# A change to a kernel

A Trainium2 kernel in Tile for eight cores. Each change is traced through the code before it is run; then its result is given, and at the end why.

## The inputs

From the reference program:

~~~python
D_MODEL = 1024
BATCH = 1
SEQ = 1024
DEPTH = 2
N_A = DEPTH // 2
N_B = DEPTH - N_A
HEAD_DIM = 64
MIX_WIDTH = D_MODEL
MEM_LEN = 256
MEM_HEADS = 4
MEM_WIDTH = MEM_HEADS * HEAD_DIM
MAIN_WIDTH = MIX_WIDTH - MEM_WIDTH
POOL_WINDOWS = (2, 4, 8, 16)
POOL_GROUPS = len(POOL_WINDOWS)
POOL_GROUP_DIM = MAIN_WIDTH // POOL_GROUPS
SWA_Q_HEADS = MAIN_WIDTH // HEAD_DIM
SWA_KV_HEADS = 4
SWA_GROUP = SWA_Q_HEADS // SWA_KV_HEADS
KV_WIDTH = 2 * SWA_KV_HEADS * HEAD_DIM
MEM_KV_WIDTH = 2 * MEM_WIDTH
WINDOW = 128
BLOCK = 128
D_FF = 4 * D_MODEL
EPS = 1e-6
kernel_name = "yoco_pool_swa_sink_hybrid"
_drawn_inputs = setup_float32
def setup_float32(seed: int = 0) -> dict:
    key = jax.random.key(0)
    ks = jax.random.split(key, 20)
    f32 = jnp.float32
    def nrm(k, shape, scale):
        return jax.random.normal(k, shape, f32) * scale
    def gain(k, shape):
        return 1.0 + 0.02 * jax.random.normal(k, shape, f32)
    return {
        "x": nrm(ks[0], (BATCH, SEQ, D_MODEL), 1.0),
        "mem": nrm(ks[1], (BATCH, MEM_LEN, D_MODEL), 1.0),
        "norm_mix": gain(ks[2], (DEPTH, D_MODEL)),
        "w_in": nrm(ks[3], (DEPTH, D_MODEL, MIX_WIDTH), D_MODEL ** -0.5),
        "pool_w": nrm(ks[4], (N_A, POOL_GROUPS, POOL_GROUP_DIM, POOL_GROUP_DIM), POOL_GROUP_DIM ** -0.5),
        "pool_scale": gain(ks[5], (N_A, MAIN_WIDTH)),
        "kv_norm": gain(ks[6], (D_MODEL,)),
        "w_kv": nrm(ks[7], (D_MODEL, KV_WIDTH), D_MODEL ** -0.5),
        "k_norm": gain(ks[8], (HEAD_DIM,)),
        "q_norm": gain(ks[9], (N_B, HEAD_DIM)),
        "sinks": nrm(ks[10], (N_B, SWA_Q_HEADS), 0.5),
        "mem_norm": gain(ks[11], (DEPTH, D_MODEL)),
        "w_mem_kv": nrm(ks[12], (DEPTH, D_MODEL, MEM_KV_WIDTH), D_MODEL ** -0.5),
        "mem_q_norm": gain(ks[13], (DEPTH, HEAD_DIM)),
        "mem_k_norm": gain(ks[14], (DEPTH, HEAD_DIM)),
        "w_out": nrm(ks[15], (DEPTH, MIX_WIDTH, D_MODEL), MIX_WIDTH ** -0.5),
        "norm_mlp": gain(ks[16], (DEPTH, D_MODEL)),
        "w_up": nrm(ks[17], (DEPTH, D_MODEL, D_FF), D_MODEL ** -0.5),
        "w_down": nrm(ks[18], (DEPTH, D_FF, D_MODEL), D_FF ** -0.5),
    }
def setup_float32(seed=0):
    import zlib
    import numpy as np
    out = dict(_drawn_inputs(seed))
    spreads = {}
    factors = {'norm_mix': 3.985,
     'pool_scale': 4.198,
     'kv_norm': 8.0,
     'k_norm': 8.0,
     'q_norm': 8.0,
     'sinks': 200.0,
     'mem_norm': 8.0,
     'mem_q_norm': 8.0,
     'mem_k_norm': 8.0,
     'norm_mlp': 2.696}
    for name, (base, spread) in spreads.items():
        noise = np.random.default_rng([zlib.crc32(name.encode()), seed]).standard_normal(out[name].shape)
        drawn = base * np.exp(spread * noise) if base else spread * noise
        out[name] = __import__('jax').numpy.asarray(drawn.astype(out[name].dtype))
    for name, factor in factors.items():
        out[name] = (out[name] * factor).astype(out[name].dtype)
    return out
def setup_inputs():
    return {k: jnp.asarray(v).astype(jnp.bfloat16) for k, v in setup_float32(0).items()}
~~~

## The kernel

This version passes the check below. Parts that the changes do not touch are left out, as marked.

~~~python
from contextlib import ExitStack
from concourse import bass, mybir
from concourse.libnrt import PhysicalAddress
from concourse.replica_groups import get_dma_mask_from_physical, logical_to_physical_core_id
F32 = mybir.dt.float32
F16 = mybir.dt.float16
BF = mybir.dt.bfloat16
ACT = mybir.ActivationFunctionType
OP = mybir.AluOpType
AX = mybir.AxisListType
EPS = 1e-6
NEG = -1.0e30
# ... lines 13 to 23 left out
def _body(tc, ins, outs, es):
    nc = tc.nc
    pe, dve, act, gp, sp = nc.tensor, nc.vector, nc.scalar, nc.gpsimd, nc.sync
    out = outs[0]
    cst = es.enter_context(tc.sbuf_pool(name="cst", bufs=1))
    wts = es.enter_context(tc.sbuf_pool(name="wts", bufs=1))
    per = es.enter_context(tc.sbuf_pool(name="per", bufs=1))
    wk = es.enter_context(tc.sbuf_pool(name="wk", bufs=2))
    ps = es.enter_context(tc.psum_pool(name="ps", bufs=2))
    def mm_ps(name):
        return ps.tile([128, 512], F32, name=name, tag="mm", bufs=6)
    def at_ps(name):
        return ps.tile([128, 512], F32, name=name, tag="mm", bufs=6)
    def tr_ps(name):
        return ps.tile([128, 8, 128], F16, name=name, tag="tr", bufs=2)
    pid = nc.partition_id()
# ... lines 40 to 48 stand in the diff
    wmk = [wts.tile([128, 8, 2, 128], BF, name="wmk0", tag="wmk0"), wts.tile([128, 8, 2, 128], BF, name="wmk1")]
    wo = [wts.tile([128, 4, 1024], BF, name="wo0", tag="wo"), None]
    wb = wts.tile([128, 4, 384], BF, name="wb")
    grow = cst.tile([32, 128], BF, name="grow")
    grow2 = cst.tile([70, 128], BF, name="grow2")
    G_MIX, G_MEM = (0, 8), (16, 24)
    G_MLP, G_KV, G_PS, G_MQ, G_MK, G_Q, G_K = (32, 40), 48, 56, 96, 98, 100, 101
# ... lines 56 to 69 stand in the diff
    gp.iota(par[:], [[0, 4], [1, 2]], base=0, channel_multiplier=0, allow_small_or_imprecise_dtypes=True)
    idc = cst.tile([128, 2], F32, name="idc")
    eps = cst.tile([128, 1], F32, name="eps")
    gp.memset(eps[:], EPS)
    ident = cst.tile([128, 128], F16, name="ident")
    gp.memset(ident[:], 1.0)
    gp.affine_select(out=ident[:], in_=ident[:], pattern=[[-1, 128]], compare_op=OP.is_equal, fill=0.0,
                     base=0, channel_multiplier=1)
    identb = cst.tile([128, 128], BF, name="identb")
    gp.tensor_copy(out=identb[:], in_=ident[:])
    gp.tensor_copy(out=idc[:, 0:1], in_=ids[:, bass.ds(pid, 1)])
    gp.tensor_copy(out=idc[:, 1:2], in_=par[:].rearrange("p a b -> p (a b)")[:, bass.ds(pid, 1)])
# ... lines 82 to 86 left out
    gp.dma_start(out=grow2[64:66, 0:64], in_=ins["mem_q_norm"][:, :])
    gp.dma_start(out=grow2[66:68, 0:64], in_=ins["mem_k_norm"][:, :])
    gp.dma_start(out=grow2[68:69, 0:64], in_=ins["q_norm"][:, :])
    gp.dma_start(out=grow2[69:70, 0:64], in_=ins["k_norm"][:].rearrange("(a c) -> a c", a=1))
    gp.dma_start(out=grow2[24:27, :], in_=ins["pool_scale"][0].rearrange("(c p) -> c p", p=128))
    gp.dma_start(out=grow2[0:16, :], in_=ins["norm_mlp"][:, :].rearrange("l (c p) -> (l c) p", p=128))
    gp.dma_start(out=grow2[16:24, :], in_=ins["kv_norm"][:].rearrange("(c p) -> c p", p=128))
    sink_raw = cst.tile([128, 6], BF, name="sink_raw")
    gp.dma_start(out=sink_raw[:], in_=ins["sinks"][0:1, :].to_broadcast([128, 6]))
# ... lines 96 to 99 left out
    gate = []
    def after(d, ins, why):
        tc.add_manual_dep(d.ins, ins.ins.name,
                          mybir.DependencyInfo(mybir.DependencyClass.Sync, mybir.DependencyReason.DATA), reason=why)
    def load(out_, in_):
        depth = ahead[0]
        d = sp.dma_start(out=out_, in_=in_)
        inflight.append(d)
        if gate:
            after(d, gate.pop(), "an exchange goes first")
        if len(inflight) > depth:
            after(d, inflight[-1 - depth], "bounded queue ahead of the exchanges")
# ... lines 112 to 123 left out
    def load_pair_cols(dst, src):
        v = src.rearrange("(c p) n -> p c n", p=128)
        for a in range(2):
            load(dst[:, :, a, :], v[:, :, bass.ds(t_ * 128 + 256 * a, 128)])
    def load_wo(l):
# ... lines 129 to 131 left out
        if l == 0:
            load(wo[l][:, 0:3, :], v[bass.ds(t_ * 384, 384), :].rearrange("(c p) n -> p c n", p=128))
        else:
            for a in range(2):
                load(wo[l][64 * a:64 * a + 64, 0:3, :], v[bass.ds(t_ * 384 + 192 * a, 192), :].rearrange("(c p) n -> p c n", p=64))
        load(wo[l][:, 3, :], v[bass.ds(t_ * 128 + 768, 128), :])
    wu = [[None] * 8, [None] * 8]
    wd = [[None] * 8, [None] * 8]
    def load_up(l, rng=range(8)):
        v = ins["w_up"][l].rearrange("(c p) n -> p c n", p=128)
        for i in rng:
# ... lines 143 to 152 stand in the diff
    load(wb[:, 0, 0:192], pw[0, 0:128, :])
    load(wb[0:64, 1, 0:192], pw[0, 128:192, :])
    load(wb[64:128, 2, 192:384], pw[1, 0:64, :])
# ... lines 156 to 162 stand in the diff
        i = slot[0]
        slot[0] += 1
        for arm in tc.SwitchCoreId([mybir.EngineType.Pool], n=128):
            L = arm.logical
            tgt = logical_to_physical_core_id(L - L % 8 + step(L % 8))
            pa = PhysicalAddress.from_phys(tgt)
            m = get_dma_mask_from_physical(arm.pa.phys, tgt)
            coll[0].remote_dma(dst, src, remote_sem=coll[0].sems[i], pid=pa.pnc, routing_id=pa.rid,
                          dma_engine_mask=m)
            inv = next(r for r in range(8) if step(r) == L % 8)
# ... lines 173 to 178 stand in the diff
        for arm in tc.SwitchCoreId([mybir.EngineType.Pool], n=128):
            L = arm.logical
            base, r = L - L % 8, L % 8
            tgt = logical_to_physical_core_id(base)
            pa = PhysicalAddress.from_phys(tgt)
            if r >= 2 and r % 2 == n:
                hs = slice(512 * n, 512 * n + 512)
                coll[0].remote_dma(gat[b][:, r // 2 - 1, hs], src[:, hs], remote_sem=coll[0].sems[i], pid=pa.pnc,
                                   routing_id=pa.rid, dma_engine_mask=get_dma_mask_from_physical(arm.pa.phys, tgt))
            if r == 0:
                tot = sum(get_dma_mask_from_physical(logical_to_physical_core_id(base + q), tgt).bit_count()
                          for q in range(2 + n, 8, 2))
                coll[0].wait_inc(coll[0].sems[i], tot, acquire=[gat[b][:, :, 512 * n:512 * n + 512]], expected_ns=2000)
# ... lines 192 to 205 left out
    def gb(base, n=128, cnt=8):
        return gcol(base, cnt).unsqueeze(2).to_broadcast([128, cnt, n])
    def small(name, n=1):
        return wk.tile([128, n], F32, name=name, tag=name, bufs=4)
    uid = [0]
    def keep(n=1):
        uid[0] += 1
        return cst.tile([128, n], F32, name=f"k{uid[0]}")
    class Stats:
# ... lines 215 to 225 left out
        def close(self, whole=False):
# ... lines 227 to 233 left out
        def need(self, *keys):
            n, ln = self.n, self.t["ln"]
            for key in keys:
                t = self.t[key] = keep()
                if key == "rs":
                    act.activation(out=t[0:n, :], in_=ln[0:n, :], func=ACT.Exp, scale=-0.5)
                elif key == "rs2":
                    act.activation(out=t[0:n, :], in_=ln[0:n, :], func=ACT.Exp, scale=-1.0)
                elif key == "nhl":
                    dve.tensor_scalar(out=t[0:n, :], in0=ln[0:n, :], scalar1=-0.5, scalar2=None, op0=OP.mult)
# ... lines 244 to 250 stand in the diff
    class Transposer:
        def __init__(self, src, n, idn):
            self.src, self.n, self.idn, self.tp = src, n, idn, [None, None]
        def pe(self, hf):
            n = self.n
            tp = self.tp[hf] = ps.tile([128, 4, 128], self.src.dtype, name="tp", tag="tr", bufs=2)
# ... lines 257 to 259 left out
        def evac(self, hf, dst, g0):
# ... lines 261 to 265 left out
    class KeyNorm:
        def __init__(self, kps, sts, col, dst):
            self.kps, self.sts, self.col, self.dst, self.n = kps, sts, col, dst, 128 * len(sts)
        def square(self):
            self.sq = wk.tile([128, 256], BF, name="ksq", tag="ksq")
            act.activation(out=self.sq[:, 0:self.n], in_=self.kps, func=ACT.Square)
        def mean(self):
            self.mp = mm_ps("ms_ps")
            for i, st in enumerate(self.sts):
                sl = slice(128 * i, 128 * i + 128)
                pe.matmul(self.mp[:, sl], bdo[:], self.sq[:, sl], start=True, stop=False)
                pe.matmul(self.mp[:, sl], onesb[:], st.t["dg"][:], start=False, stop=True)
        def rsqrt(self):
            n = self.n
            self.rk = wk.tile([128, 256], F32, name="rk", tag="rk")
            act.activation(out=self.rk[:, 0:n], in_=self.mp[:, 0:n], func=ACT.Ln)
            act.activation(out=self.rk[:, 0:n], in_=self.rk[:, 0:n], func=ACT.Exp, scale=-0.5)
        def apply(self):
            for a in range(2):
                pr = slice(64 * a, 64 * a + 64)
                dve.scalar_tensor_tensor(out=self.dst[pr, a, :], in0=self.kps[pr], scalar=kg[pr, self.col:self.col + 1],
                                         in1=self.rk[pr, 0:self.n], op0=OP.mult, op1=OP.mult)
    def halves(ap):
        return ap.rearrange("p (x y) -> p x y", y=64)[:, ::3, :]
    class Queries:
# ... lines 291 to 294 left out
        def square(self):
            n = 128 * self.nt
            self.sq = wk.tile([128, 512], BF, name="qsq", tag="qsq")
            act.activation(out=self.sq[:, 0:n], in_=self.qps[:, 0:n], func=ACT.Square)
        def mean(self):
            n = 128 * self.nt
            self.sp = mm_ps("st_ps")
            pe.matmul(self.sp[:, 0:n], bdo[:], self.sq[:, 0:n], start=True, stop=False)
            pe.matmul(self.sp[:, 0:n], onesb[:], self.st.t["dg"][:].unsqueeze(1).to_broadcast([128, self.nt, 128]),
                      start=False, stop=True)
        def rsqrt(self):
            n = 128 * self.nt
            self.rq = wk.tile([128, 512], F32, name="rq", tag="zr")
            act.activation(out=self.rq[:, 0:n], in_=self.sp[:, 0:n], func=ACT.Ln)
            act.activation(out=self.rq[:, 0:n], in_=self.rq[:, 0:n], func=ACT.Exp, scale=-0.5)
        def apply(self):
            n = 128 * self.nt
            self.qT = wk.tile([128, 512], F16, name="qT", tag="qT", bufs=3)
            dve.tensor_tensor(out=self.qT[:, 0:n], in0=self.qps[:, 0:n], in1=self.rq[:, 0:n], op=OP.mult)
    class Unit:
        def finish_p(self, other=None):
            dve.reciprocal(out=self.sm[:], in_=self.sm[:])
            for a, eng in ((1, other or dve), (0, dve)):
                eng.tensor_scalar(out=self.e[:, a, 0:256], in0=self.e[:, a, 0:256], scalar1=self.sm[:, a:a + 1],
                                  scalar2=None, op0=OP.mult)
        def turn(self):
            self.tp = ps.tile([128, 4, 128], F16, name="ptp", tag="tr", bufs=2)
            for a in range(2):
                for c in range(2):
                    pe.transpose(self.tp[:, 2 * a + c, :], self.e[:, a, 128 * c:128 * c + 128], ident[:])
        def turn_evac(self):
            self.pT = wk.tile([128, 4, 128], F16, name="pT", tag="pT", bufs=3)
            act.copy(out=self.pT[:], in_=self.tp[:])
        def pv(self):
            self.o = mm_ps("o_ps")
            for k in range(4):
                a, c = k // 2, k % 2
                pe.matmul(self.o[:, 0:128], self.values(c, a), self.pT[:, k, :], start=(k == 0), stop=(k == 3))
        def out(self):
            dve.tensor_copy(out=self.dst, in_=self.o[:, 0:128])
    class MemUnit(Unit):
        def __init__(self, l, q, tile_, dst):
            self.l, self.q, self.t, self.dst = l, q, tile_, dst
        def values(self, c, a):
            return mvp[self.l][:, c, 128 * a:128 * a + 128]
        def scores(self):
            self.s = mm_ps("s_ps")
            pe.matmul(self.s[:], self.q.qT[:, 128 * self.t:128 * self.t + 128],
                      mkp[self.l][:].rearrange("p a m -> p (a m)"), start=True, stop=True)
        def logits(self):
            self.s3 = self.s[:].rearrange("p (a m) -> p a m", a=2)
            self.nb = small("mnb", 2)
            dve.tensor_reduce(out=self.nb[:], in_=self.s3, axis=AX.X, op=OP.max, negate=True)
        def exps(self):
            self.e = wk.tile([128, 2, 260], F16, name="se", tag="se", bufs=3)
            self.sm = small("ssm", 2)
            for a in range(2):
                act.activation(out=self.e[:, a, 0:256], in_=self.s3[:, a, :], func=ACT.Exp, bias=self.nb[:, a:a + 1],
                               accum_out=self.sm[:, a:a + 1])
    sbt = [per.tile([128, 2, 260], F32, name=f"sbt{i}", tag=f"sb{i}") for i in range(3)]
    class SwaUnit(Unit):
# ... lines 356 to 367 stand in the diff
            self.ng = small("sng", 2)
            for a in range(2):
                dve.tensor_tensor_reduce(out=sb[:, a, 0:256].rearrange("p (k m) -> p k m", k=2), in0=s4[:, a],
                                         in1=bias[:, 2 * self.i + a], scale=-1.0,
                                         scalar=nsink[:, 3 * a + self.i:3 * a + self.i + 1],
                                         op0=OP.add, op1=OP.min, accum_out=self.ng[:, a:a + 1])
        def exps(self):
            sb = sbt[self.i]
            self.e = wk.tile([128, 2, 260], F16, name="se", tag="se", bufs=3)
            self.sm = small("ssm", 2)
            for a in range(2):
                act.activation(out=self.e[:, a, 0:257], in_=sb[:, a, 0:257], func=ACT.Exp, scale=-1.0,
                               bias=self.ng[:, a:a + 1], accum_out=self.sm[:, a:a + 1])
    h = [per.tile([128, 1024], F32, name=f"h{b}") for b in range(2)]
    h16 = [per.tile([128, 1024], F16, name=f"hh{b}") for b in range(2)]
    zT = [per.tile([128, 16, 128], BF, name=f"zT{b}", tag=f"z{b}") for b in range(2)]
    xT_ = [per.tile([128, 8, 128], F16, name=f"xTa{b}") for b in range(2)]
    xK_ = [per.tile([128, 8, 128], F16, name=f"xTk{b}", tag=f"xk{b}") for b in range(2)]
    aT_ = [per.tile([128, 4, 128], F16, name=f"aT{b}") for b in range(2)]
    HS = (slice(0, 512), slice(512, 1024))
    sent = {}
    def partial_steps(b, nk, lfn, rfn, key, base, exp_ns, scale=None, per_step=2, late=None):
        part = wk.tile([128, 1024], F16, name="part", tag="part")
        p = [None, None]
        def mms(n, k0):
            if k0 == 0:
                p[n] = mm_ps("po")
            for k in range(k0, min(k0 + per_step, nk)):
                pe.matmul(p[n][:], lfn(k), rfn(k, n), start=(k == 0), stop=(k == nk - 1))
            if k0 + per_step >= nk:
                hs = HS[n]
                ev = act.activation(out=part[:, hs], in_=p[n][:], func=ACT.Copy, scale=1.0 if scale is None else scale())
                sent[key, b, n] = ev
                xchg(recvs[key, b, n][:], part[:, hs], lambda r: r ^ 1, exp_ns)
                add = lambda: (gp if late == "pool" else dve).tensor_tensor(out=h[b][:, hs], in0=base[:, hs],
                                                                            in1=part[:, hs], op=OP.add)
                if late is None or late == "pool":
                    add()
                else:
                    late.append(add)
        return [lambda n=n, k0=k0: mms(n, k0) for n in range(2) for k0 in range(0, nk, per_step)]
    def sum16(b, key, n):
        dve.tensor_tensor(out=h16[b][:, HS[n]], in0=h[b][:, HS[n]], in1=recvs[key, b, n][:], op=OP.add)
    def sum32(b, key, n):
        gp.tensor_tensor(out=h[b][:, HS[n]], in0=h[b][:, HS[n]], in1=recvs[key, b, n][:], op=OP.add)
    def out_steps(l, b, base, per_step=2, late=None):
        return partial_steps(b, 4, lambda k: aT_[b][:, k, :], lambda k, n: wo[l][:, k, 512 * n:512 * n + 512], "o", base,
                             (3000, 1500)[l], per_step=per_step, late=late)
    mst = {}
    def mlp_in_steps(l, b):
        st, tr = Stats(), Transposer(h16[b], 128, ident)
        def turn(n):
            tr.pe(n)
            tr.evac(n, xT_[b], G_MLP[l])
            st.half(h16[b], n)
# ... lines 423 to 429 left out
    def up_steps(l, b):
        z = [None]
        def step(i, m):
# ... lines 433 to 437 left out
            if m == 3:
                zr = wk.tile([128, 512], F32, name="zr", tag="zr")
                act.activation(out=zr[:], in_=z[0][:], func=ACT.Relu)
                dve.tensor_tensor(out=zT[b][:, 4 * i:4 * i + 4, :].rearrange("p m t -> p (m t)"),
                                  in0=zr[:], in1=z[0][:], op=OP.mult)
# ... lines 443 to 449 stand in the diff
            f()
    def weave(main, fills):
        for i, f in enumerate(main):
            f()
            run(fills.get(i, []))
    hones = cst.tile([128, 2], BF, name="hones")
    gp.memset(hones[:], 0.0)
    gp.memset(hones[0:64, 0:1], 1.0 / 64)
    gp.memset(hones[64:128, 1:2], 1.0 / 64)
    bdo = cst.tile([128, 128], BF, name="bdo")
    gp.memset(bdo[:], 0.0)
    gp.memset(bdo[0:64, 0:64], 1.0 / 64)
    gp.memset(bdo[64:128, 64:128], 1.0 / 64)
    onesb = cst.tile([128, 128], BF, name="onesb")
    gp.memset(onesb[:], 1.0)
    mkp = [per.tile([128, 2, 256], F16, name=f"mkp{l}") for l in range(2)]
    mvp = [per.tile([128, 2, 256], F16, name=f"mvp{l}") for l in range(2)]
    for z in (mkp[0], mvp[0]):
        gp.memset(z[:], 0.0)
# ... lines 469 to 478 stand in the diff
    def mem_T(l, c):
        tr = Transposer(mem_sb[c], 128, identb)
        for hf in range(2):
            tr.pe(hf)
            tr.evac(hf, memT[l][:, :, 128 * c:128 * c + 128], G_MEM[l])
    def mem_kv_steps(l):
        kn = [None]
        def k():
            kp = mm_ps("mk_ps")
            proj_T(kp[:, 0:256], lambda c: wmk[l][:, c, 0, :], memT[l], slice(0, 256))
            kn[0] = KeyNorm(kp[:, 0:256], mem_st, l, mkp[l])
            kn[0].square()
        def v(mc):
            vp = mm_ps("mv_ps")
            for c in range(8):
                pe.matmul(vp[:, 0:128], memT[l][:, c, 128 * mc:128 * mc + 128], wmk[l][:, c, 1, :],
                          start=(c == 0), stop=(c == 7))
            act.activation(out=halves(mvp[l][:, mc, :]), in_=vp[:, 0:128].rearrange("p (a y) -> p a y", a=2),
                           func=ACT.Copy, scale=mem_st[mc]["rs"])
# ... lines 498 to 501 left out
    def x_T(src, n, st, dst):
        tr = Transposer(src, n, identb)
        for hf in range(2):
            tr.pe(hf)
            tr.evac(hf, dst, G_MIX[0])
    def in_proj0(dst, xT, n, st):
        up = mm_ps("u_ps")
        for c in range(8):
            pe.matmul(up[0:n, 0:384], xT[:, c, :], wi[0][:, c, :], start=(c == 0), stop=(c == 7))
        act.activation(out=dst[:], in_=up[0:n, 0:384], func=ACT.Copy, scale=st["rs"])
# ... lines 512 to 530 stand in the diff
        for oc, ks in enumerate(((0, 1), (0, 1, 2, 3), (2, 3))):
            for i, k in enumerate(ks):
                pe.matmul(mx[:, 128 * oc:128 * oc + 128], wb[:, k, 128 * oc:128 * oc + 128], dT[:, k, :],
                          start=(i == 0), stop=(i == len(ks) - 1))
        dve.tensor_tensor(out=aT_[b][:, 0:3, :], in0=mx[:, 0:384].rearrange("p (c t) -> p c t", c=3),
                          in1=gb(G_PS, 128, 3), op=OP.mult)
    def build_bias():
        btmp = wk.tile([128, 512], F32, name="btmp", tag="zr")
# ... lines 539 to 554 left out
    fm = cst.tile([128, 1], F32, name="fm")
    sfac = cst.tile([128, 1], F32, name="sfac")
    wj = cst.tile([128, 2], F32, name="wj")
    wm = cst.tile([128, 4], F32, name="wm")
    rwj = cst.tile([128, 2], F32, name="rwj")
    rz = cst.tile([128, 2], F32, name="rz")
    tmp2 = cst.tile([128, 48], F32, name="tmp2")
    band_t = wk.tile([128, 256], F32, name="band_t", tag="zr")
    dio = iot[:]
    iot2 = wk.tile([128, 128], F32, name="iot2", tag="zr")
    bands = (band_t[:, 0:128], band_t[:, 128:256])
    fz = cst.tile([128, 1], F32, name="fz")
# ... lines 567 to 574 stand in the diff
    dve.tensor_scalar(out=fz[:], in0=ng0[:], scalar1=-1.0, scalar2=1.0, op0=OP.mult, op1=OP.add)
    dve.tensor_scalar(out=fm[:], in0=ng0[:], scalar1=-NEG, scalar2=NEG, op0=OP.mult, op1=OP.add)
    dve.tensor_scalar(out=sfac[:], in0=tf[:], scalar1=15.0 / 16, scalar2=-1.0, op0=OP.mult, op1=OP.add)
# ... lines 578 to 594 stand in the diff
    def band_consts():
        for j in range(2):
            dve.scalar_tensor_tensor(out=bands[j], in0=dio, scalar=wj[:, j:j + 1], in1=ge0[:], op0=OP.is_lt, op1=OP.mult)
            dve.scalar_tensor_tensor(out=pow1[:, j, :], in0=bands[j], scalar=rwj[:, j:j + 1], in1=ident[:],
                                     op0=OP.mult, op1=OP.subtract)
    def band_edge():
        dve.reciprocal(out=cnt, in_=cnt)
        dve.tensor_copy(out=pow0[:, :, 16:128], in_=pow1[:, :, 16:128])
# ... lines 603 to 612 stand in the diff
    pe.transpose(gt_ps[:, 0:32], grow[:], identb[0:32, 0:32])
    dve.tensor_copy(out=gc1[:], in_=gt_ps[:, 0:32])
    for c in range(2):
        mem_T(0, c)
        x_T(xs[1 - c], 128, xst[1 - c], xT_[1 - c])
    for c in range(2):
        mem_st[c].full(mem_sb[c])
        mem_st[c].close(True)
        mem_st[c].need("rs", "dg")
# ... lines 622 to 628 stand in the diff
    mk = mem_kv_steps(0)
    mk[0]()
    band_consts()
    for b in (1, 0):
        q0[b] = Queries(1, xst[b])
        q0[b].proj(0, lambda c: wq[0][:, c, :], xT_[b])
        q0[b].square()
    mk[2]()
    gain_tables()
    mk[4]()
    for b in (1, 0):
        q0[b].mean()
        q0[b].rsqrt()
        q0[b].apply()
    m0 = {b: MemUnit(0, q0[b], 0, aT_[b][:, 3, :]) for b in (1, 0)}
# ... lines 644 to 649 stand in the diff
    m0[1].exps()
# ... lines 651 to 657 stand in the diff
    pool_d(1)
    m0[0].exps()
    m0[1].pv()
    m0[1].out()
    pool_mx(1)
    pool_d(0)
    m0[0].finish_p()
    m0[0].turn()
    m0[0].turn_evac()
    adds = []
# ... lines 668 to 675 left out
    gate.extend([sent["o", 1, 1]] * 2)
    load_up(0, range(4, 8))
    load_down(0)
    mi = mlp_in_steps(0, 1)
    mi[0]()
    op0[1]()
    mi[1]()
    mi[2]()
    mi[3]()
# ... lines 685 to 708 stand in the diff
            self.tr.pe(n)
            self.tr.evac(n, xK_[self.b], G_KV)
        def square(self, n):
            self.st.half(h16[self.b], n)
        def close(self):
            self.st.close()
            self.st.need("dg")
        def xT(self, n):
            self.tr.evac(n, xT_[self.b], G_MIX[1])
# ... lines 718 to 722 left out
        def v(self):
            self.vp = mm_ps("v_ps")
            for c in range(8):
                pe.matmul(self.vp[:, 0:128], xK_[self.b][:, c, :], wkv[:, c, 1, :], start=(c == 0), stop=(c == 7))
        def norm(self):
            self.kn.mean()
            self.kn.rsqrt()
        def apply(self):
            self.kn.apply()
# ... lines 732 to 739 stand in the diff
            j = (3, 0, 1, 2)[i]
# ... lines 741 to 841 stand in the diff
    final(0, 1)
    store(0)
~~~

## The check

Each version is built for the chip and then run in the instruction-level simulator with its race detector on. The run must end, and the outputs must be finite and agree with the reference within bounds. A version can fail by a data race, a semaphore race, a deadlock, NaN or inf, wrong values, a read of memory that it has not written, or a refusal by the build. The simulator fills memory that was never written with NaN and refuses most reads of bytes that still belong to an earlier tile. Tile gives a tile its slot at its first write; tiles of one tag take their slots in the order in which the code first writes them, while other ready work may be reordered; a deadlock over slots is found when the kernel is built.

## Change 1, to the kernel above

~~~diff
--- before.py
+++ after.py
@@ -40,9 +40,10 @@
     t_ = pid % 2
     g_ = pid // 2
     recvs = {(k, b, n): per.tile([128, 512], F16, name=f"rc_{k}{b}{n}") for k in "od" for b in (1, 0) for n in (0, 1)}
-    kvp = [per.tile([128, 512], F16, name=f"kvp{i}") for i in range(3)]
+    kvo = [per.tile([128, 512], F16, name=f"kvo{b}") for b in range(2)]
+    kvr = [per.tile([128, 512], F16, name=f"kvr{b}") for b in range(2)]
     gat = [per.tile([128, 3, 1024], BF, name=f"gat{b}") for b in range(2)]
-    NX = 21
+    NX = 22
     slot = [0]
     wi = [wts.tile([128, 8, 384], BF, name="wi0", tag="wi"), None]
     wq = [wts.tile([128, 8, 128], BF, name="wq0", tag="wq"), None]
@@ -56,14 +57,15 @@
     act.dma_start(out=grow[0:16, :], in_=ins["norm_mix"][:, :].rearrange("l (c p) -> (l c) p", p=128))
     act.dma_start(out=grow[16:32, :], in_=ins["mem_norm"][:, :].rearrange("l (c p) -> (l c) p", p=128))
     xs = [per.tile([128, 1024], BF, name=f"x{b}", tag=f"xk{b}") for b in range(2)]
-    xh = per.tile([16, 1024], BF, name="xh", tag="fin0")
+    xh = per.tile([32, 1024], BF, name="xh", tag="fin0")
     mem_sb = [per.tile([128, 1024], BF, name=f"mem{c}", tag=f"sb{c}") for c in range(2)]
     x = ins["x"]
     for c in range(2):
         act.dma_start(out=mem_sb[c][:], in_=ins["mem"][0, 128 * c:128 * c + 128, :])
     for b in (1, 0):
-        sp.dma_start(out=xs[b][:], in_=x[0, bass.ds(g_ * 256 + 128 * b, 128), :])
-    sp.dma_start(out=xh[:], in_=x[0, bass.ds((g_ * 256 + 1008) % 1024, 16), :])
+        sp.dma_start(out=xs[b][:], in_=x[0, bass.ds(g_ * 128 + 512 * (1 - b), 128), :])
+    sp.dma_start(out=xh[0:16, :], in_=x[0, bass.ds((g_ * 128 + 1008) % 1024, 16), :])
+    sp.dma_start(out=xh[16:32, :], in_=x[0, bass.ds(g_ * 128 + 496, 16), :])
     ids = cst.tile([128, 8], F32, name="ids")
     gp.iota(ids[:], [[1, 8]], base=0, channel_multiplier=0, allow_small_or_imprecise_dtypes=True)
     par = cst.tile([128, 4, 2], F32, name="par")
@@ -143,10 +145,10 @@
             wu[l][i] = wts.tile([128, 8, 256], BF, name=f"wu{l}_{i}", tag=f"wu{i}")
             load(wu[l][i][:], v[:, :, 256 * i:256 * i + 256])
     def load_down(l):
-        v = ins["w_down"][l].rearrange("(i c p) n -> i p c n", p=128, c=2)
+        v = ins["w_down"][l].rearrange("(i c p) (a n) -> a i p c n", p=128, c=4, a=2)
         for i in range(8):
-            wd[l][i] = wts.tile([128, 2, 1024], BF, name=f"wd{l}_{i}", tag=f"wd{i}")
-            load(wd[l][i][:], v[i])
+            wd[l][i] = wts.tile([128, 4, 512], BF, name=f"wd{l}_{i}", tag=f"wd{i}")
+            load(wd[l][i][:], v[i // 4, i % 4])
     load_pair_cols(wmk[0], ins["w_mem_kv"][0])
     load_wi(0)
     pw = ins["pool_w"][0]
@@ -156,7 +158,6 @@
     load(wb[:, 3, 192:384], pw[1, 64:192, :])
     load_wo(0)
     ahead[0] = 2
-    load_pair_cols(wmk[1], ins["w_mem_kv"][1])
     load_up(0, range(4))
     coll = []
     def xchg(dst, src, step, exp_ns=1500):
@@ -173,6 +174,23 @@
             frm = logical_to_physical_core_id(L - L % 8 + inv)
             coll[0].wait_inc(coll[0].sems[i], get_dma_mask_from_physical(frm, arm.pa.phys).bit_count(), acquire=[dst],
                         expected_ns=exp_ns)
+    def kv_send(b):
+        i = slot[0]
+        slot[0] += 1
+        for arm in tc.SwitchCoreId([mybir.EngineType.Pool], n=128):
+            L = arm.logical
+            base, r = L - L % 8, L % 8
+            if b == 1 or r < 6:
+                tgt = logical_to_physical_core_id(base + (r + 2) % 8)
+                pa = PhysicalAddress.from_phys(tgt)
+                dst = kvr[1] if b == 1 and r < 6 else kvr[0]
+                coll[0].remote_dma(dst[:], kvo[b][:], remote_sem=coll[0].sems[i], pid=pa.pnc, routing_id=pa.rid,
+                                   dma_engine_mask=get_dma_mask_from_physical(arm.pa.phys, tgt))
+            if b == 1 or r >= 2:
+                frm = logical_to_physical_core_id(base + (r + 6) % 8)
+                dst = kvr[1] if b == 1 and r >= 2 else kvr[0]
+                coll[0].wait_inc(coll[0].sems[i], get_dma_mask_from_physical(frm, arm.pa.phys).bit_count(),
+                                 acquire=[dst[:]], expected_ns=3000)
     def gather(b, n, src):
         i = slot[0]
         slot[0] += 1
@@ -244,7 +262,7 @@
                 elif key == "dg":
                     et = small("et")
                     dve.tensor_scalar(out=et[:], in0=self.t["ms"][:], scalar1=EPS, scalar2=EPS, op0=OP.add, op1=OP.mult)
-                    t = self.t[key] = wk.tile([128, 128], BF, name="dg", tag="dg", bufs=4)
+                    t = self.t[key] = wk.tile([128, 128], BF, name="dg", tag="dg", bufs=6)
                     dve.tensor_scalar(out=t[:], in0=ident[:], scalar1=et[:], scalar2=None, op0=OP.mult)
         def __getitem__(self, key):
             return self.t[key][0:self.n, :]
@@ -356,12 +374,15 @@
         def __init__(self, b, i, q, dst):
             self.b, self.i, self.q, self.dst = b, i, q, dst
         def values(self, c, a):
-            return kvp[self.b + c][:, 256 + 128 * a:384 + 128 * a]
+            return (kvr, kvo)[c][self.b][:, 256 + 128 * a:384 + 128 * a]
         def scores(self):
             self.s = mm_ps("s_ps")
-            for k in (1, 0) if self.b == 1 else (0, 1):
-                pe.matmul(self.s[:, 256 * k:256 * k + 256], self.q.qT[:, 128 * self.i:128 * self.i + 128],
-                          kvp[self.b + k][:, 0:256], start=True, stop=True)
+            b, qT = self.b, self.q.qT[:, 128 * self.i:128 * self.i + 128]
+            pe.matmul(self.s[:, 256:512], qT, kvo[b][:, 0:256], start=True, stop=True)
+            pe.matmul(self.s[:, 0:256], qT, kvr[b][:, 0:256], start=True, stop=(b == 0))
+            if b == 1:
+                pe.matmul(self.s[:, 0:256], onesb[0:1, :], fmr[:].unsqueeze(1).to_broadcast([1, 2, 128]),
+                          start=False, stop=True)
         def logits(self):
             s4 = self.s[:].rearrange("p (k a m) -> p a k m", k=2, a=2)
             sb = sbt[self.i]
@@ -443,7 +464,7 @@
         return [lambda i=i, m=m: step(i, m) for i in range(4) for m in range(4)]
     def down_steps(l, b, late=None):
         return partial_steps(b, 16, lambda k: zT[b][:, k, :],
-                             lambda k, n: wd[l][k // 2][:, k % 2, 512 * n:512 * n + 512], "d", h[b], (2500, 1500)[l],
+                             lambda k, n: wd[l][4 * n + k // 4][:, k % 4, :], "d", h[b], (2500, 1500)[l],
                              scale=lambda: mst[b]["rs2"], late=late)
     def run(steps):
         for f in steps:
@@ -469,10 +490,10 @@
     memT = [per.tile([128, 8, 256], F16, name=f"memT{l}", tag=f"mT{l}") for l in range(2)]
     mem_st = [Stats(), Stats()]
     xst = [Stats(), Stats()]
-    sth = Stats(16)
-    xhT = per.tile([128, 8, 16], F16, name="xhT")
+    sth = Stats(32)
+    xhT = per.tile([128, 8, 32], F16, name="xhT")
     u = [per.tile([128, 384], F16, name=f"u{b}") for b in range(2)]
-    uh = per.tile([16, 384], F16, name="uh")
+    uh = per.tile([32, 384], F16, name="uh")
     q0 = {}
     nsink = cst.tile([128, 6], F32, name="nsink")
     bias = cst.tile([128, 6, 2, 128], F32, name="bias")
@@ -512,19 +533,15 @@
     dT_, mx_ = {}, {}
     def pool_d(b):
         d = mm_ps("d_ps")
-        own = (pow0, pow1)[b]
+        own, prev = ((pow1, ppr1), (pow0, ppr0))[b]
         spec = ((0, 0, 0, 1), (128, 1, 0, 2), (384, 2, 1, 1))
         for col, ck, j0, nj in spec:
             dst = d[:, col:col + 128 * nj]
             pe.matmul(dst, u[b][:, 128 * ck:128 * ck + 128],
                       own[:, j0:j0 + nj, :].rearrange("p j t -> p (j t)"), start=True, stop=False)
-            if b == 1:
-                pe.matmul(dst, u[0][:, 128 * ck:128 * ck + 128],
-                          ppr1[:, j0:j0 + nj, :].rearrange("p j t -> p (j t)"), start=False, stop=True)
-            else:
-                pe.matmul(dst, uh[:, 128 * ck:128 * ck + 128],
-                          ppr0[:, j0:j0 + nj, :].rearrange("p j t -> p (j t)"), start=False, stop=True)
-        dT_[b] = wk.tile([128, 4, 128], F16, name="dT", tag="dT")
+            pe.matmul(dst, uh[:, 128 * ck:128 * ck + 128],
+                      prev[:, j0:j0 + nj, :].rearrange("p j t -> p (j t)"), start=False, stop=True)
+        dT_[b] = wk.tile([128, 4, 128], F16, name="dT", tag="pT", bufs=3)
         act.copy(out=dT_[b][:].rearrange("p s t -> p (s t)"), in_=d[:])
     def pool_mx(b):
         mx, dT = mm_ps("mx_ps"), dT_[b]
@@ -567,8 +584,9 @@
     cnt = tmp2[:, 0:32].rearrange("p (j t) -> p j t", j=2)
     pow1 = cst.tile([128, 2, 128], F16, name="pow1")
     pow0 = cst.tile([128, 2, 128], F16, name="pow0")
-    ppr1 = cst.tile([128, 2, 128], F16, name="ppr1")
-    ppr0 = cst.tile([16, 2, 128], F16, name="ppr0")
+    ppr1 = cst.tile([32, 2, 128], F16, name="ppr1")
+    ppr0 = cst.tile([32, 2, 128], F16, name="ppr0")
+    fmr = cst.tile([1, 128], BF, name="fmr")
     dve.tensor_copy(out=idf[:], in_=idc[:, 0:1])
     dve.tensor_copy(out=tf[:], in_=idc[:, 1:2])
     dve.tensor_scalar(out=ng0[:], in0=idf[:], scalar1=2.0, scalar2=None, op0=OP.is_ge)
@@ -578,17 +596,20 @@
     for j in range(2):
         dve.tensor_scalar(out=wj[:, j:j + 1], in0=tf[:], scalar1=6.0 * (j + 1), scalar2=2.0 * (j + 1),
                           op0=OP.mult, op1=OP.add)
-    dve.tensor_scalar(out=wm[:, 0:2], in0=wj[:], scalar1=-128.0, scalar2=None, op0=OP.add)
+    dve.tensor_scalar(out=wm[:, 0:2], in0=wj[:], scalar1=-32.0, scalar2=None, op0=OP.add)
     dve.tensor_scalar(out=wm[:, 2:4], in0=wj[:], scalar1=-16.0, scalar2=None, op0=OP.add)
     dve.reciprocal(out=rwj[:], in_=wj[:])
     dve.tensor_scalar(out=rz[:], in0=rwj[:], scalar1=ng0[:], scalar2=None, op0=OP.mult)
+    gp.memset(ppr0[:], 0.0)
+    gp.memset(fmr[:], 1.0)
+    gp.tensor_scalar(out=fmr[:], in0=fmr[:], scalar1=fm[0:1, :], scalar2=None, op0=OP.mult)
     ge0 = iot2
     gp.tensor_scalar(out=ge0[:], in0=dio, scalar1=0.0, scalar2=None, op0=OP.is_ge)
     for j in range(2):
         w1 = wj[:, j:j + 1]
-        gp.tensor_scalar(out=ppr1[:, j, :], in0=dio, scalar1=wm[:, j:j + 1], scalar2=rwj[:, j:j + 1],
+        gp.tensor_scalar(out=ppr1[:, j, :], in0=dio[0:32], scalar1=wm[0:32, j:j + 1], scalar2=rwj[0:32, j:j + 1],
                          op0=OP.is_lt, op1=OP.mult)
-        gp.tensor_scalar(out=ppr0[:, j, :], in0=dio[0:16], scalar1=wm[0:16, 2 + j:3 + j],
+        gp.tensor_scalar(out=ppr0[0:16, j, :], in0=dio[0:16], scalar1=wm[0:16, 2 + j:3 + j],
                          scalar2=rz[0:16, j:j + 1], op0=OP.is_lt, op1=OP.mult)
         gp.tensor_scalar(out=cnt[:, j], in0=tok1[:], scalar1=w1, scalar2=w1, op0=OP.min, op1=OP.subtract)
         gp.tensor_scalar(out=cnt[:, j], in0=cnt[:, j], scalar1=fz[:], scalar2=w1, op0=OP.mult, op1=OP.add)
@@ -603,10 +624,10 @@
         for j in range(2):
             dve.tensor_tensor(out=cnt[:, j], in0=cnt[:, j], in1=bands[j][:, 0:16], op=OP.mult)
             dve.tensor_tensor(out=pow0[:, j, 0:16], in0=cnt[:, j], in1=ident[:, 0:16], op=OP.subtract)
-    for z in (*gat, mkp[1], mvp[1]):
+    for z in (*gat, mkp[1], mvp[1], *kvr, *kvo):
         gp.memset(z[:], 0.0)
     coll.append(es.enter_context(tc.collective(
-        replica_groups=[list(range(8))], shared_outs=[*[r[:] for r in recvs.values()], kvp[0][:], *[q[:] for q in gat]],
+        replica_groups=[list(range(8))], shared_outs=[*[r[:] for r in recvs.values()], *[q[:] for q in kvr], *[q[:] for q in gat]],
         sems=NX)))
     es.enter_context(tc.manual_schedule(engines={mybir.EngineType.PE, mybir.EngineType.DVE, mybir.EngineType.Activation}))
     gt_ps = ps.tile([128, 128], BF, name="gt_ps", tag="tr", bufs=2)
@@ -622,7 +643,7 @@
         xst[1 - c].full(xs[1 - c])
         xst[1 - c].close(True)
         xst[1 - c].need("rs", "dg")
-    x_T(xh, 16, sth, xhT)
+    x_T(xh, 32, sth, xhT)
     sth.full(xh)
     sth.close(True)
     sth.need("rs")
@@ -644,6 +665,7 @@
     mk[1]()
     mk[3]()
     in_proj0(u[1], xT_[1], 128, xst[1])
+    in_proj0(uh, xhT, 32, sth)
     m0[1].scores()
     m0[0].scores()
     m0[1].logits()
@@ -651,7 +673,6 @@
     band_edge()
     m0[0].logits()
     in_proj0(u[0], xT_[0], 128, xst[0])
-    in_proj0(uh, xhT, 16, sth)
     m0[1].finish_p()
     m0[1].turn()
     m0[1].turn_evac()
@@ -685,24 +706,22 @@
     run(adds[2:])
     mi[4]()
     mi, mk = mlp_in_steps(0, 0), mem_kv_steps(1)
-    weave(up_steps(0, 1), {0: mi[0:1], 2: mi[1:3], 5: mi[3:], 6: [lambda: mem_T(1, 0)], 8: [lambda: mem_T(1, 1)],
-                           10: mk[0:1], 12: mk[1:2], 13: mk[2:3], 14: mk[3:4], 15: mk[4:]})
-    def late_consts():
-        dve.tensor_scalar(out=nsink[:], in0=sink_raw[:], scalar1=-1.0, scalar2=None, op0=OP.mult)
-        for z in (kvp[1], kvp[2]):
-            dve.memset(z[:], 0.0)
-        for i in range(3):
-            dve.tensor_copy(out=sbt[i][:, :, 256], in_=nsink[:].rearrange("p (a i) -> p i a", a=2)[:, i])
-    weave(up_steps(0, 0), {4: [late_consts], 8: [build_bias]})
     wkv = wts.tile([128, 8, 2, 128], BF, name="wkv", tag="wmk0")
     ahead[0] = 4
     load_pair_cols(wkv, ins["w_kv"])
     load_wi(1)
+    load_pair_cols(wmk[1], ins["w_mem_kv"][1])
     ahead[0] = 2
+    weave(up_steps(0, 1), {0: mi[0:1], 2: mi[1:3], 5: mi[3:], 8: [lambda: mem_T(1, 0)], 10: [lambda: mem_T(1, 1)]})
+    def late_consts():
+        dve.tensor_scalar(out=nsink[:], in0=sink_raw[:], scalar1=-1.0, scalar2=None, op0=OP.mult)
+        for i in range(3):
+            dve.tensor_copy(out=sbt[i][:, :, 256], in_=nsink[:].rearrange("p (a i) -> p i a", a=2)[:, i])
+    weave(down_steps(0, 1), {2: [late_consts], 4: [build_bias]})
     st1, q1 = [Stats(), Stats()], {}
     class Front:
         def __init__(self, b):
-            self.b, self.st, self.tr, self.dst = b, st1[b], Transposer(h16[b], 128, ident), kvp[b + 1]
+            self.b, self.st, self.tr, self.dst = b, st1[b], Transposer(h16[b], 128, ident), kvo[b]
         def sum(self, n):
             sum16(self.b, "d", n)
         def turn(self, n):
@@ -732,8 +751,7 @@
             self.st.need("rs")
             act.activation(out=halves(self.dst[:, 256:512]), in_=self.vp[:, 0:128].rearrange("p (a y) -> p a y", a=2),
                            func=ACT.Copy, scale=self.st["rs"])
-            if self.b == 1:
-                xchg(kvp[0][:], self.dst[:], lambda r: (r + 2) % 8, 3000)
+            kv_send(self.b)
         def q(self, i):
             if i == 0:
                 self.qs = Queries(4, self.st)
@@ -741,101 +759,86 @@
             self.qs.proj(j, (lambda c: wi[1][:, c, 128 * j:128 * j + 128]) if j < 3 else (lambda c: wq[1][:, c, :]),
                          xT_[self.b])
     F1, F0 = Front(1), Front(0)
-    def load_wo1():
-        gate.extend([sent["d", 1, 0]] * 3)
-        load_wo(1)
-    weave(down_steps(0, 1), {7: [load_wo1], 12: [lambda: F1.sum(0)], 14: [lambda: F1.turn(0), lambda: F1.xT(0), lambda: F1.square(0)]})
-    gate.extend([sent["d", 1, 1]] * 2)
+    weave(up_steps(0, 0), {4: [lambda: F1.sum(0)], 6: [lambda: F1.turn(0), lambda: F1.xT(0), lambda: F1.square(0)],
+                           9: [lambda: F1.sum(1)], 10: [lambda: F1.turn(1), lambda: F1.square(1), F1.close, lambda: F1.xT(1)],
+                           13: [F1.k], 14: [F1.v], 15: [F1.norm]})
+    load_wo(1)
     load_up(1)
+    m1 = {b: MemUnit(1, None, 3, aT_[b][:, 3, :]) for b in (1, 0)}
+    ua = [m1[1]] + [SwaUnit(1, i, None, aT_[1][:, i, :]) for i in range(3)]
+    ub = [m1[0]] + [SwaUnit(0, i, None, aT_[0][:, i, :]) for i in range(3)]
+    def set_q(units, qs):
+        for w in units:
+            w.q = qs
+    def parts(units, k):
+        n, fs = len(units), []
+        if k + 1 < n:
+            fs.append(units[k + 1].scores)
+        if 0 <= k < n:
+            fs += [units[k].logits, units[k].exps]
+        if 0 <= k - 1 < n:
+            fs.append(units[k - 1].finish_p)
+        if 0 <= k - 3 < n:
+            fs.append(units[k - 3].out)
+        if 0 <= k - 1 < n:
+            fs += [units[k - 1].turn, units[k - 1].turn_evac]
+        if 0 <= k - 2 < n:
+            fs.append(units[k - 2].pv)
+        return fs
     adds = []
     weave(down_steps(0, 0, adds), {
-        3: [lambda: F1.sum(1)], 5: [lambda: F1.turn(1), lambda: F1.square(1), F1.close, lambda: F1.xT(1)],
-        7: [F1.k], 8: [lambda: adds[0](), F1.v], 10: [F1.norm], 12: [F1.apply, lambda: F0.sum(0)],
-        14: [lambda: F0.turn(0), lambda: F0.square(0)]})
-    gate.extend([sent["d", 0, 1]] * 2)
+        0: [F1.apply, lambda: F1.q(0)], 1: [lambda: F1.q(1), mk[0]], 2: [lambda: F1.q(2)], 3: [lambda: F1.q(3), lambda: F1.qs.square()],
+        4: [mk[1], mk[2]], 5: [lambda: F1.qs.mean(), lambda: F1.qs.rsqrt(), mk[3]], 6: [lambda: F1.qs.apply(), mk[4]],
+        7: [lambda: set_q(ua, F1.qs)], 8: [*parts(ua, -1), lambda: sum32(1, "d", 0), lambda: sum32(1, "d", 1)], 9: parts(ua, 0),
+        11: [lambda: adds[0]()], 12: parts(ua, 1), 14: [lambda: F0.sum(0)], 15: [lambda: F0.turn(0), lambda: F0.square(0)]})
     load_down(1)
-    for i in range(4):
-        F1.q(i)
-    q1[1] = F1.qs
-    q1[1].square()
+    a1, a0 = [], []
+    o1, o0 = out_steps(1, 1, h[1], 4, a1), out_steps(1, 0, h[0], 4, a0)
     F0.xT(0)
+    run(parts(ua, 2))
     adds[1]()
+    run(parts(ua, 3))
     F0.sum(1)
     F0.square(1)
     F0.turn(1)
-    q1[1].mean()
+    run(parts(ua, 4))
     F0.k()
     F0.close()
+    F0.xT(1)
+    F0.v()
+    run(parts(ua, 5))
     F0.norm()
-    q1[1].rsqrt()
-    q1[1].apply()
-    m1 = {b: MemUnit(1, None, 3, aT_[b][:, 3, :]) for b in (1, 0)}
-    m1[1].q = q1[1]
-    m1[1].scores()
-    F0.v()
+    run(parts(ua, 6))
     F0.apply()
-    m1[1].logits()
-    F0.xT(1)
-    m1[1].exps()
-    units = [SwaUnit(1, i, q1[1], aT_[1][:, i, :]) for i in range(3)] + [m1[0]] + \
-            [SwaUnit(0, i, None, aT_[0][:, i, :]) for i in range(3)]
-    a1, a0 = [], []
-    o1, o0 = out_steps(1, 1, h[1], 1, a1), out_steps(1, 0, h[0], 4, a0)
-    mi = mlp_in_steps(1, 1)
-    def q_finish():
-        F0.q(2)
-        F0.q(3)
-        F0.qs.square()
-    def q_norm():
-        m1[1].pv()
-        F0.qs.mean()
-        F0.qs.rsqrt()
-    def q_apply():
-        m1[1].out()
-        F0.qs.apply()
-        for w in units[3:]:
-            w.q = F0.qs
-    def first_mask():
-        gp.tensor_scalar(out=bias[:, :, 0], in0=bias[:, :, 0], scalar1=fm[:], scalar2=None, op0=OP.add)
-    def sums(b):
-        for n in range(2):
-            sum32(b, "d", n)
-    hooks = {(0, 1): [m1[1].finish_p, m1[1].turn, m1[1].turn_evac, q_finish], (1, 3): [q_norm, lambda: sums(1)],
-             (2, 1): [q_apply], (2, 3): [first_mask, lambda: units[3].scores()], (3, 3): [lambda: sums(0)],
-             (5, 3): o1[0:4], (6, 1): o1[4:8], (6, 3): [lambda: a1[0]()], (7, 0): [lambda: a1[1](), mi[0]],
-             (8, 0): [mi[1], mi[2]], (9, 0): [mi[3]], (9, 3): [mi[4]]}
-    units[0].scores()
+    run(o1)
     F0.q(0)
     F0.q(1)
-    n = len(units)
-    for k in range(n + 3):
-        if k + 1 < n and k != 2:
-            units[k + 1].scores()
-        run(hooks.get((k, 0), []))
-        if k < n:
-            units[k].logits()
-            units[k].exps()
-        run(hooks.get((k, 1), []))
-        if 0 <= k - 1 < n:
-            units[k - 1].finish_p(gp if k < 6 else dve)
-        if 0 <= k - 3 < n:
-            units[k - 3].out()
-        if 0 <= k - 1 < n:
-            units[k - 1].turn()
-            units[k - 1].turn_evac()
-        if 0 <= k - 2 < n:
-            units[k - 2].pv()
-        run(hooks.get((k, 3), []))
+    sum32(0, "d", 0)
+    sum32(0, "d", 1)
+    F0.q(2)
+    F0.q(3)
+    F0.qs.square()
+    run(a1)
+    F0.qs.mean()
+    F0.qs.rsqrt()
+    F0.qs.apply()
+    set_q(ub, F0.qs)
+    mi = mlp_in_steps(1, 1)
+    run(parts(ub, -1))
+    run(mi[0:2])
+    run(parts(ub, 0))
+    run(mi[2:])
+    mi = mlp_in_steps(1, 0)
+    weave(up_steps(1, 1), {2: parts(ub, 1), 6: parts(ub, 2), 10: parts(ub, 3), 13: parts(ub, 4), 15: parts(ub, 5)})
+    weave(down_steps(1, 1), {1: parts(ub, 6), 2: o0[0:1], 4: o0[1:2], 6: a0, 10: mi[0:1], 11: mi[1:2], 14: mi[2:3], 15: mi[3:]})
     fin = [per.tile([128, 1024], BF, name=f"fin{b}", tag=f"mT{b}") for b in range(2)]
     def final(b, n):
         dve.tensor_tensor(out=fin[b][:, HS[n]], in0=h[b][:, HS[n]], in1=recvs["d", b, n][:], op=OP.add)
         gather(b, n, fin[b])
     def store(b):
-        sp.dma_start(out=out[0, 128 * b:128 * b + 128, :], in_=fin[b][:])
-        sp.dma_start(out=out[0, 256:1024, :].rearrange("(g b p) d -> b p g d", b=2, p=128)[b], in_=gat[b][:])
-    mi = mlp_in_steps(1, 0)
-    weave(up_steps(1, 1), {1: o0[0:1], 3: o0[1:2], 6: a0, 10: mi[0:1], 11: mi[1:2], 14: mi[2:3], 15: mi[3:]})
-    run(down_steps(1, 1))
+        r0 = 512 * (1 - b)
+        sp.dma_start(out=out[0, r0:r0 + 128, :], in_=fin[b][:])
+        sp.dma_start(out=out[0, r0 + 128:r0 + 512, :].rearrange("(g p) d -> p g d", p=128), in_=gat[b][:])
     weave(up_steps(1, 0), {2: [lambda: final(1, 0)], 8: [lambda: final(1, 1)]})
     store(1)
     weave(down_steps(1, 0), {13: [lambda: final(0, 0)]})
~~~

### Trace

1. The hunks in order.
- `kvp` (3 tiles) becomes `kvo`, `kvr` (2 each); `NX` 21 to 22.
- `xh` has 32 rows; `xs` and `xh` read other rows of `x`.
- `load_down` cuts tiles by output column half.
- `load_pair_cols(wmk[1])` moves later.
- `kv_send` is new.
- `dg` bufs 4 to 6.
- `SwaUnit` reads `kvr`/`kvo` and adds a K=1 matmul with `fmr`.
- `down_steps` index, `sth`, `xhT`, `uh` sizes.
- `pool_d` operands; `dT` moves to tag `pT`.
- `ppr0`, `ppr1`, `fmr`, `wm` constants.
- Memsets and `shared_outs` lists.
- `in_proj0(uh)` moves earlier.
- The layer schedule and `store` are rewritten; several `gate.extend` lines go.

2. Row mapping. With g=`g_`, `xs[1]` holds rows 128g and `xs[0]` rows 512+128g: blocks g and 4+g. `xh[0:16]` starts at (128g+1008)%1024, the 16 rows before block g; `xh[16:32]` starts at 128g+496, the 16 before block 4+g. The last trip g=3 ends at row 896. `store` puts b=1 at row 0 and gathered g=1..3 at 128..512; b=0 at 512. The mapping agrees on both ends.

3. Pooling. Do 32 halo rows pick up wrong taps? For `ppr1` row p is offset p-32, so the test is t-p < w-32, which is `wm[:,0:2]`. At w=16, p<=15 gives t-p >= -15, never below -16, so the first 16 rows contribute zero. `ppr0` is memset over 32 rows, then rows 0:16 are written with `rz`, zero for `ng0`=0, so g=0 drops its wrapped halo. `((pow1, ppr1), (pow0, ppr0))[b]` gives b=1 the edge-corrected `pow0`, and b=1 now holds block 0 at g=0. `band_edge()` still stands before `pool_d(1)`. Both contraction operands of the second matmul have 32 partitions.

4. Tag `pT`, 3 slots: first writes run `m0[1].turn_evac`, `pool_d(1)`, `pool_d(0)`, `m0[0].turn_evac`. Before the fourth, `m0[1].pv()` has released the first. No wait is circular.

5. `load_down`: `"(i c p) (a n) -> a i p c n"` with c=4, a=2; tile i is `v[i // 4, i % 4]`, a column half and 512 rows. The reader takes `wd[l][4*n + k//4][:, k%4, :]`: n=0,k=0 gives tile 0; n=1,k=7 tile 5, c=3; n=1,k=15 tile 7, c=3. Rows 128k, columns 512n each time. Bytes per tile stay at 4096.

6. `kv_send`. Predecessors: block g from core group g-1's `kvo[1]`; block 4 (g=0,b=0) from group 3's `kvo[1]`; block 4+g from group g-1's `kvo[0]`. For b=1, r=0..5 target `kvr[1]` of r+2, r=6,7 target `kvr[0]` of 0,1. Receivers r>=2 wait on `kvr[1]`, r=0,1 on `kvr[0]`. For b=0, r<6 send and r>=2 wait. Each waiting core has exactly one sender, `(r+6)%8`, and the count uses that sender's mask. Can one semaphore be met by two increments? Each call takes its own slot: 8 "o", 8 "d", 2 KV and 4 gather give 22 = `NX`.

7. Who writes each byte of `kvr`, `kvo` first? The `gp.memset` loop before the collective covers all four, so off-diagonal zeros exist and cores 0,1 read zeros from `kvr[1]`. Each `kvr` is in `shared_outs` and gets one remote write per core. Readers stand after `acquire=[dst[:]]` in the code. `kvo` is never rewritten after being sent.

8. Mask for block 0. `fm` is NEG when `ng0`=0, else 0; `fmr` = 1*fm, finite in bf16. In `scores`, the own half starts the bank, then `[0:256]` starts again. The Trainium skill's PSUM page says a first matmul clears the bank's bits, not its data; the own half is complete, so its values stay. The third matmul has `start=False` on columns whose bits the second just set, so it adds. It contracts over `onesb[0:1, :]` (1 by 128) and a 1 by 256 broadcast, both bf16: legal. At g=0 the logits of `[0:256]` become about -1e30 and exp gives 0. The bias is no longer changed between blocks, consistent with `first_mask` being gone.

9. `dg` lifetimes: two `xst`, two `mem_st`, then F1, F0: six tiles, six slots. The two `mem_st` tiles are read late, by layer 1's `mk` steps, after F1's tile is written; with six none is recycled.

10. Shared tags under the new order. `mem_T(1, 0)` and `mem_T(1, 1)` at `up_steps(0, 1)` steps 8 and 10 read `mem_sb`; `late_consts` writes `sbt` on tags sb0, sb1 in `down_steps(0, 1)` step 2, later. `xT_[1]` is rewritten by F1 during `up_steps(0, 0)`, after `up_steps(0, 1)`; `xT_[0]` after `up_steps(0, 0)`. `load_up(1)` and `load_down(1)` each follow the last readers of their tags, and `load_wo(1)` follows layer 0's output steps. `wmk[1]` is loaded before `mk[0]`.

11. PSUM "mm", 6 slots. `up_steps(0, 0)` step 15: z, `kps`, `vp`, `mp` = 4. In `down_steps(0, 0)`: step 1 holds po, queries, mk key; the printed call order leaves the contents of `mk[1]`..`mk[4]` partly unseen, but at most a value tile, a mean tile and `st_ps` join, six at the peak, and value tiles are evacuated at once. At step 8 the first po is already evacuated. Tag "tr", 2 slots: F0's second tile stays open over `parts(ua, 4)`, which opens one more; `F0.xT(1)` then releases it.

12. Attention loop `parts`, n=4: k=-1 scores 0; k=0 scores 1, logits 0; k=2 scores 3, pv 0; k=3 out 0; k=5 pv 3; k=6 out 3. `run(o1)` follows `parts(ua, 6)`; `o0` follows `parts(ub, 6)`. `a0` is filled at steps 2 and 4, consumed at 6, before `mi[0:1]` at 10.

13. Reused `recvs`. Could the partner's layer-1 "d" land before `sum32` reads layer 0's? The partner's "d" needs this core's layer-1 "o"; `sum32(1, ...)` precedes `run(o1)` and `sum32(0, ...)` precedes `o0` on the same Pool queue, which the Trainium skill's PSUM page gives as strict FIFO. Its GPSIMD page warns that consecutive Pool instructions do not act as a barrier between cores, but many dependent exchanges lie between. `sum16` reads h before `sum32` rewrites it, `adds[0]` and `adds[1]` before each F0 sum. Removed gates only ordered weight loads.

14. Hang over exchanges: Pool waits follow one code order on every core; `kv_send(0)` waits depend only on the neighbour's `F0.apply`, which needs no later exchange. No cycle appears.

15. Space per partition: +1024 (KV), +512 (`dg`), +256 (`xhT`), +256 (`fmr`), -2048 (old `dT`): net 0.

16. Every suspicion closed. The riskiest new access is the read of `kvr` after a remote write whose target depends on the core, closed by the `acquire=[dst[:]]` line with matching arms. The residual risk lies in left-out lines and the reused `recvs`. The forecast is that the version should pass.

Verdict before the run: it passes the check (chance of passing: 77 in 100).

### Result

The version failed with a data race.

~~~text
concourse.bass_interp.WorkerRaceCondition: Worker process crashed during simulation: 1 (exit code 1), 3 (exit code 1), 4 (exit code 1), 6 (exit code 1), 7 (exit code 1), 8 (exit code 1)
Worker 1 raised bass_rust.RaceCondition: Multi-core race on rc_d10_120: prior op issued by core 0, current op issued by core 1 (detected on core 0)
WRITE(rc_d10_120) without proper synchronization with prior op READ(rc_d10_120) which is core 0 Pool instruction #60, but this WRITE is only synchronized with core 0 Pool instructions through #59.
Prior Instruction I-3365 :  PL TensorTensor wait:S[DVE_88]>=101 out=[dt.float32@h1_206_set:[[1024, 128], [1, 512]]] in=[dt.float32@h1_206_set:[[1024, 128], [1, 512]], dt.float16@rc_d10_120_set:[[512, 128], [1, 512]]] op=AluOpType.add  update:S[Pool_88]++1 layer=timed_kernel
Current Instruction I-5420 :  PL RemoteDMAHostgenTriggerAnt wait:S[monotonic_255]>=R[Pool_monotonic_255_cnt] out=[dt.float16@rc_d10_120_set:[[512, 128], [1, 512]]] in=[dt.float16@part_4861_set:[[1024, 128], [1, 512]]] local_sem_update=SyncUpdate(sync_type='semaphore', id=146, ant_name='DMAHOSTGEN3_88', update_mode='sem-add-imm', update_value=16, update_reg=None) dma_engine_masks=[65535] alu_ops=[0] n_srcs=[1] n_dsts=[1] dst_core_ids=[4] dst_routing_ids=[0] dst_write_sems=[115] dst_write_sem_names=['collective_14_88'] src_core_ids=[256] src_read_sems=[256] src_read_sem_names=['']  layer=timed_k [cut]
Prior Instruction Traceback:
File "kernel.py", line 23, in kernel
_body(tc, ins, outs, es)
File "kernel.py", line 789, in _body
weave(down_steps(0, 0, adds), {
File "kernel.py", line 475, in weave
run(fills.get(i, []))
File "kernel.py", line 471, in run
f()
File "kernel.py", line 792, in <lambda>
7: [lambda: set_q(ua, F1.qs)], 8: [*parts(ua, -1), lambda: sum32(1, "d", 0), lambda: sum32(1, "d", 1)], 9: parts(ua, 0),
~~~

## Why change 1 failed

Another version passed the same check. Against the failing version:

~~~diff
--- before.py
+++ after.py
@@ -406,7 +406,7 @@
     xK_ = [per.tile([128, 8, 128], F16, name=f"xTk{b}", tag=f"xk{b}") for b in range(2)]
     aT_ = [per.tile([128, 4, 128], F16, name=f"aT{b}") for b in range(2)]
     HS = (slice(0, 512), slice(512, 1024))
-    sent = {}
+    sent, read = {}, {}
     def partial_steps(b, nk, lfn, rfn, key, base, exp_ns, scale=None, per_step=2, late=None):
         part = wk.tile([128, 1024], F16, name="part", tag="part")
         p = [None, None]
@@ -419,6 +419,8 @@
                 hs = HS[n]
                 ev = act.activation(out=part[:, hs], in_=p[n][:], func=ACT.Copy, scale=1.0 if scale is None else scale())
                 sent[key, b, n] = ev
+                if key == "o" and (b, 0) in read:
+                    after(ev, read[b, n], "the peer may write the receive buffer again")
                 xchg(recvs[key, b, n][:], part[:, hs], lambda r: r ^ 1, exp_ns)
                 add = lambda: (gp if late == "pool" else dve).tensor_tensor(out=h[b][:, hs], in0=base[:, hs],
                                                                             in1=part[:, hs], op=OP.add)
@@ -430,6 +432,9 @@
     def sum16(b, key, n):
         dve.tensor_tensor(out=h16[b][:, HS[n]], in0=h[b][:, HS[n]], in1=recvs[key, b, n][:], op=OP.add)
     def sum32(b, key, n):
+        if key == "d":
+            read[b, n] = gp.tensor_tensor(out=h[b][:, HS[n]], in0=h[b][:, HS[n]], in1=recvs[key, b, n][:], op=OP.add)
+            return
         gp.tensor_tensor(out=h[b][:, HS[n]], in0=h[b][:, HS[n]], in1=recvs[key, b, n][:], op=OP.add)
     def out_steps(l, b, base, per_step=2, late=None):
         return partial_steps(b, 4, lambda k: aT_[b][:, k, :], lambda k, n: wo[l][:, k, 512 * n:512 * n + 512], "o", base,
~~~

The message names the pair. Core 0's Pool #60, `sum32(1, "d", 0)`, reads `rc_d10` from layer 0, and core 1's layer-1 "d" send writes that buffer again. The last data from core 0 that this send needs comes with core 0's layer-1 "o" send. The "o" send stands after #60 in the code, but its data wait is for `ev`, the ScalarE evacuation into `part`. Nothing that feeds `ev` waits for #60 to complete, so the write is ordered only "through #59". The deciding rule comes from the message and the GPSIMD page: a later place in Pool's queue is not completion.

The passing kernel had the same `sum32` reads. There `finish_p(gp if k < 6 else dve)` ran Pool work after `sums(1)` and `sums(0)`. Its result went through `turn`, `pv` and `out` into `aT_` and the "o" matmuls, so waiting for that later Pool count covered the sums. `parts` calls `finish_p` without `gp` and removes this link.

The repair records the read in `sum32`, and `after(ev, read[b, n], ...)` makes `ev` wait for it. This is a real ordering, so it cures the race.

On a chip the peer needs all of `up_steps(1, 1)` and the n=0 half of `down_steps(1, 1)` between the "o" data and that write, so likely only the checker objects; not run.

The trace in hindsight. Step 13 asked the right question and closed it wrongly: "`sum32(1, ...)` precedes `run(o1)` ... on the same Pool queue". It took FIFO issue for completion, although it cited the GPSIMD warning beside it, and then leaned on "many dependent exchanges lie between". None of those exchanges was followed back to the `sum32` instruction. The printed `partial_steps` shows that "o" waits for `ev`, and `ev` for matmuls on `aT_`; with `finish_p` on `dve`, no Pool result after the sums enters that chain. The removed line `units[k - 1].finish_p(gp if k < 6 else dve)` was never examined for the waits that went with it.

Step 14 treats `wait_inc` as Pool waits in queue order. By default it executes nothing itself and holds later accesses to the `acquire=` buffers. Step 7's "one remote write per core" for each `kvr` is wrong for cores 0 and 1, whose `kvr[1]` receives none. Step 15's bytes recount to net 0.

To carry over. When a change moves work off the Pool engine in a kernel that reuses remote receive buffers, follow the peer's next write back to the completion of the last local read. A later trigger on the same queue is not that link.
